# A change to a kernel

A Trainium2 kernel in raw Bass. Each change is traced through the code before it is run; then its result is given, and at the end why.

## The inputs

From the reference program:

~~~python
D_MODEL = 1024
BATCH = 1
SEQ = 512
DEPTH = 2
HEAD_DIM = 64
BLOCK = 128
A_HEADS = 8
A_KV = 2
WINDOW = 128
B_HEADS = 8
B_KV = 2
GRID_W = 64
C_WIDTH = 512
C_GROUPS = 4
C_GROUP_DIM = C_WIDTH // C_GROUPS
CHUNK = 128
N_BRANCH = 3
BRANCH_WIDTH = 512
ROPE_THETA = 10000.0
MEM_LEN = 256
X_HEADS = 4
X_HEAD_DIM = 128
X_WIDTH = X_HEADS * X_HEAD_DIM
D_FF = 2816
CONV_W = 3
ALPHA = (2 * DEPTH) ** 0.25
BETA = (8 * DEPTH) ** -0.25
LN_EPS = 1e-5
RMS_EPS = 1e-6
A_Q_W = A_HEADS * HEAD_DIM
A_KV_W = A_KV * HEAD_DIM
B_Q_W = B_HEADS * HEAD_DIM
B_KV_W = B_KV * HEAD_DIM
IN_SIZES = (A_Q_W, A_KV_W, A_KV_W, B_Q_W, B_KV_W, B_KV_W, 2 * C_WIDTH, N_BRANCH * D_MODEL)
D_IN = sum(IN_SIZES)
N_EVEN = (DEPTH + 1) // 2
N_ODD = DEPTH // 2
EPS = 1e-6
A_HEADS_2 = 4
A_WIDTH = D_MODEL // 2
HEAD_DIM_2 = A_WIDTH // A_HEADS_2
IDX_HEADS = 16
IDX_DIM = 64
TOPK_MAX = 256
Q_BLOCK = 128
ROPE_THETA_2 = 500000.0
POOL_WINDOWS = (2, 4, 8, 16)
B_WIDTH = D_MODEL - A_WIDTH
IN_AB = sum(AB_SIZES)
def setup_inputs(seed=0):
    out = dict(first_inputs(seed))
    for name, value in second_inputs(seed + 1).items():
        if name != "x":
            out[name + "_2"] = value
    return out
def setup_inputs(seed=0):
    import zlib
    import numpy as np
    out = dict(_drawn_inputs(seed))
    spreads = {}
    factors = {'b_gate': 3.674,
     'a_sink': 8.0,
     'b_q_gain': 8.0,
     'b_k_gain': 8.0,
     'c_ln_g': 7.98,
     'c_ln_b': 7.997,
     'c_bs': 8.0,
     'f_conv_b': 4.037,
     'norm_cross_2': 8.0,
     'norm_mem_2': 5.796,
     'a_q_norm_2': 8.0,
     'a_k_norm_2': 8.0,
     'conv_b_in_2': 5.536,
     'conv_dw_b_2': 3.269,
     'conv_ln_b_2': 6.31,
     'cross_q_norm_2': 8.0,
     'cross_k_norm_2': 8.0}
    for name, (base, spread) in spreads.items():
        noise = np.random.default_rng([zlib.crc32(name.encode()), seed]).standard_normal(out[name].shape)
        drawn = base * np.exp(spread * noise) if base else spread * noise
        out[name] = __import__('jax').numpy.asarray(drawn.astype(out[name].dtype))
    for name, factor in factors.items():
        out[name] = (out[name] * factor).astype(out[name].dtype)
    return out
~~~

## The kernel

This version passes the check below. Parts that the changes do not touch are left out, as marked.

~~~python
import numpy as np
import concourse.bass as bass
from concourse import mybir
from contextlib import ExitStack
F32 = mybir.dt.float32
F32R = mybir.dt.float32r
ALU = mybir.AluOpType
ACT = mybir.ActivationFunctionType
AX = mybir.AxisListType
S = 512
D = 1024
NT = 4
# ... lines 13 to 16 left out
RMS_EPS = 1e-6
# ... lines 18 to 41 left out
HEAD = 4
# ... lines 43 to 55 left out
class Events:
    def __init__(self, known, handles):
        self.known, self.handles = known, handles
        self.at, self.n = {}, dict.fromkeys(SEMS, 0)
    def up(self, sem, *names, by=1):
        self.n[sem] += by
        for name in names:
            assert name not in self.at, name
            self.at[name] = (sem, self.n[sem])
        return self.handles[sem], by
# ... lines 66 to 72 left out
class Engine:
    def __init__(self, e):
        self.e, self.seen = e, {}
    def wait_ge(self, handle, value):
        if value and self.seen.get(str(handle), 0) < value:
            self.seen[str(handle)] = value
            if self.e is not DRY:
                self.e.wait_ge(handle, value)
# ... lines 81 to 87 left out
class Gemm:
    def __init__(self, si, kind, tag, nk, pieces, op, orient, nout, gain=None, per=None, width=S, base=0):
        self.si, self.kind, self.tag, self.nk, self.pieces, self.op = si, kind, tag, nk, tuple(pieces), op
        self.orient, self.nout, self.gain, self.width, self.base = orient, nout, gain, width, base
        self.cols = sum(p[3] - p[2] for p in self.pieces)
        self.per = per or max(1, 1024 // self.cols)
        self.nu = -(-nk // self.per)
        self.unit, self.grp = {}, []
# ... lines 96 to 105 stand in the diff
    while live:
        for item in list(live):
            for _ in range(item[1]):
                try:
                    next(item[0])
                except StopIteration:
                    live.remove(item)
                    break
# ... lines 114 to 122 left out
def beside(main, *others):
    for _ in main:
        for g, r in others:
            for _ in range(r):
                next(g, None)
def chain(*fs):
    for f in fs:
        yield from f()
class Script:
    def __init__(self, total):
        self.total = total
# ... lines 134 to 140 stand in the diff
        self.items.append(item)
    def take(self):
        b, before = self.free.pop(0)
        self.bank.append(b)
        self.prev.append(before)
        return len(self.bank) - 1
    def give(self, g):
        self.free.append((self.bank[g], g))
# ... lines 149 to 157 left out
    def gemm(self, G, evac, head=False, tail=None):
        G.grp = [self.take() for _ in range(G.nout)]
        outs = list(range(G.nout))
        steps, q = [], min(HEAD, G.nu)
        if head:
            groups = [((0,), (0, 1)), ((1,), (2, 3))] if G.orient == "F" else [((t,), (t,)) for t in range(NT)]
            for n, (part, tiles) in enumerate(groups):
                if n == 0:
                    steps.append(("turn", tiles[-1]))
                for u in range(q):
                    if u == max(0, q - (LEAD if G.orient == "F" else LEADT)) and n + 1 < len(groups):
                        steps.append(("turn", groups[n + 1][1][-1]))
                    steps.append((u, outs, part[0]) if G.orient == "F" else (u, [part[0]], None))
            steps += [(u, outs, None) for u in range(q, G.nu)]
        elif tail is not None:
            q = min(TAIL, G.nu)
            steps += [(u, outs, None) for u in range(G.nu - q)]
            for t in range(NT):
                steps += [(u, [t], None) for u in range(G.nu - q, G.nu)]
# ... lines 177 to 182 stand in the diff
                self.turn_upto(s[1])
# ... lines 184 to 189 stand in the diff
            if u not in G.unit:
                gain = None if G.gain is None else (G.gain[0], G.gain[1] + ks[0])
                G.unit[u] = self.use((ks[0], len(ks), G.pieces, gain))
# ... lines 193 to 200 left out
    def ev(self, G):
        def evac(o):
            self.add("ev", G, o)
            self.give(G.grp[o])
        return evac
    def step_rest(self, n=1):
        for _ in range(n):
            if self.rest:
                kind, si, t = self.rest.pop(0)
                if kind == "norm":
# ... lines 211 to 216 stand in the diff
    def close(self, si, t):
        self.add("ev", self.last_res, t)
        self.give(self.last_res.grp[t])
        self.norm(si, t)
    def turn_x(self, si, t):
        for j in (0, 4):
            g = self.take()
# ... lines 224 to 230 left out
    def residual(self, si, name, idx, nk, op, norm=True, first=True, base=0):
        for hf in range(2):
# ... lines 233 to 239 left out
            def tail(t):
                if t < 2:
                    self.close(si, t)
                elif t == 2:
                    self.turn_x(si, 0)
                else:
                    late = [("norm", si, 2), ("turn", si, 2), ("norm", si, 3)] if si in (2, 5) else \
# ... lines 247 to 256 stand in the diff
                self.give(g)
            if 2 <= i <= n + 1:
                g = self.take()
                self.add("pt", A, i - 2, g)
                self.give(g)
            if later and later[0][0] < i:
                later.pop(0)[1]()
            if 3 <= i <= n + 2:
                j = i - 3
                t, q = A.items[j]
                if q % A.per == 0:
                    grp[t, q // A.per] = self.take()
                g = grp[t, q // A.per]
                self.add("pv", A, j, g)
                if q % A.per == A.per - 1:
                    self.add("on", A, j, g, no)
                    self.give(g)
                    later.append((i + 1, lambda t=t, c=q // A.per, no=no: put(t, c, no)))
# ... lines 275 to 280 stand in the diff
            self.add("oput", A, t, c, no, g)
            self.give(g)
        return f
# ... lines 284 to 302 left out
    def mixer1(self, l):
        si = 3 * l
        flag = set()
        self.add("mix_loads", l)
        def proj(br, c0):
            G = Gemm(si, "qk", (l, br), 8, (("w_in", l, c0, c0 + 512),), "x", "T", 4)
            yield from self.gemm(G, self.ev(G), head=br == "A" and l > 0)
            G = Gemm(si, "kv", (l, br), 8, (("w_in", l, c0 + 512, c0 + 768),), "x", "T", 4)
            yield from self.gemm(G, self.ev(G))
            flag.add("got" + br)
# ... lines 313 to 335 left out
        def prologue(br):
            for t in range(NT):
                if br == "B":
                    self.add("head_norm", l, t)
                self.add("rope", l, br, t)
                for _ in range(2 if br == "B" else 1):
                    yield
                for part in range(2):
                    g = self.take()
                    self.add("qk_turn", l, br, t, part, g)
                    self.give(g)
# ... lines 347 to 364 left out
        pb = projB()
# ... lines 366 to 378 left out
    def cross1(self, l):
        si = 3 * l + CROSS
        self.add("gb_loads", si)
        G = Gemm(si, "xk", l, 8, (("x_wkv", l, 0, 512),), "mem", "F", 4, width=256)
        self.step_rest()
        for _ in self.gemm(G, self.ev(G)):
            self.step_rest()
        G = Gemm(si, "xv", l, 8, (("x_wkv", l, 512, 1024),), "mem", "T", 2)
        for _ in self.gemm(G, self.ev(G)):
            self.step_rest()
# ... lines 389 to 395 stand in the diff
        if one:
            self.add("gb_loads", si)
        up, down = ("f_w_up", "f_w_down") if one else (None, "ffn_w_down_2")
# ... lines 399 to 412 left out
    def mixer2(self):
        si = MIXER2
        gain = ("n_mix", 0)
        n_iq, n_ik, n_q = [0, 0], [0], [0, 0]
        done = set()
        scored = {}
        def part(kind, tag, c0, c1, orient="T", per=None, head=False, count=None):
# ... lines 420 to 492 left out
        def prologue():
            for which in range(2):
                while n_q[which] < NT:
                    yield
                for t in range(NT):
                    self.add("mq_norm", which, t)
                    yield
                    g = self.take()
                    self.add("mq_turn", which, t, g)
                    self.give(g)
                pro.add(which)
        def pools():
            for c, win in enumerate(POOL_W):
                self.add("pool_sum", c)
                for _ in range(c + 1):
                    yield
                self.add("pool_out", c)
                yield
                g = self.take()
                self.add("pool_mm", c, g)
                yield
                yield
                self.add("pool_ev", c, g)
                self.give(g)
# ... lines 517 to 523 stand in the diff
            if mem and n == 0:
                self.add("mem2_load", si + 1)
            if mem and n == 4:
                self.add("mem2_split", si + 1)
    def convmod(self):
        si = CONVMOD
        gain = ("n_mix", 8)
        ready = set()
        def proj():
            for m in (0, 2, 4, 6):
                pieces = (("conv_w_in_2", 0, 1024 + m * 128, 1024 + m * 128 + 256),
                          ("conv_w_in_2", 0, m * 128, m * 128 + 256))
                G = Gemm(si, "cin", m, 8, pieces, "x", "F", 4, gain=gain)
                ev = self.ev(G)
                def evac(o, m=m, ev=ev):
                    ev(o)
                    if o >= 2:
                        ready.add(m + o - 2)
                yield from self.gemm(G, evac, head=m == 0)
            for q, m in enumerate(PEC):
                self.add("conv_pe_split", m, q)
                g = self.take()
                for j in range(31):
                    self.add("conv_pe", m, q, j, g)
                    if j % 4 == 3:
                        yield
                self.add("conv_pe_ev", m, g)
                self.give(g)
# ... lines 552 to 562 left out
        def conv_pool(m):
# ... lines 564 to 586 left out
    def cross2(self, l):
        si = 6 + 3 * l + CROSS
        got = [0] * 4
        gm, gx = ("n_mem", l * 8), ("n_cross", l * 8)
        self.add("c2_loads", l)
        def proj(j, name, cg, op, n, gain):
            G = Gemm(si, "craw", (l, j), 8, ((name, l, cg * 512, cg * 512 + 512),), op, "T", n, gain=gain)
            ev = self.ev(G)
            def evac(o):
# ... lines 596 to 623 stand in the diff
        self.ins, self.out = ins, out
        self.parked = nc.dram_tensor("park", (S, D), F32, kind="Internal").ap()
        sb = lambda n, s, d=F32: ctx.enter_context(nc.sbuf_tensor(n, s, d))
        self.x = sb("x", [128, NT, D])
# ... lines 628 to 633 left out
        self.st = sb("st", [128, 320])
        self.ar = sb("ar", [128, NU])
        self.bk = [ctx.enter_context(nc.psum_tensor(f"bk{i}", [128, 512], F32)) for i in range(8)]
# ... lines 637 to 663 left out
        self.mrs = self.st[:, 248:250]
# ... lines 665 to 671 left out
        self.sc = t4(u(6656, 2048))
# ... lines 673 to 695 left out
        self.craws = [t4(u(q, 2048)) for q in (8192, 10240)]
        self.cq2 = u(12288, 512)
        self.cgain = [u(12800, 256), u(13056, 256)]
        self.pb = {"A": u(6656, 1152), "B": u(6656, 1536), "X": u(6144, 768), "M": self.gbf[:, 0:1536],
                   "C": u(8192, 768)}
# ... lines 701 to 703 left out
        self.scale = {"A": 0.125, "B": 0.125, "X": 128 ** -0.5, "M": 128 ** -0.5, "C": 256 ** -0.5}
        self.nm, self.sm, self.e8 = self.st[:, 128:160], self.st[:, 160:192], self.st[:, 192:200]
# ... lines 706 to 710 left out
        return self.cst[:, a:a + n]
    def p(self, name, i=0, n=None):
        a, m = PAR[name]
# ... lines 714 to 719 stand in the diff
        return self.ob[A.name[0]][:, (no % 2) * 512:(no % 2) * 512 + 512]
    def pbuf(self, A, i):
        k0, k1 = A.keys(A.items[i][0])
        return self.pb[A.name[0]][:, (i % 3) * A.wide:(i % 3) * A.wide + (k1 - k0) * 128]
    def ptbuf(self, A, i):
        k0, k1 = A.keys(A.items[i][0])
        return self.pt[A.name[0]][:, (i % 2) * A.wide:(i % 2) * A.wide + (k1 - k0) * 128]
# ... lines 727 to 730 left out
def rope_views(m, br, t):
# ... lines 732 to 735 left out
    src, dst = v(m.qk3[br][:, t, :]), v(m.ro[br][t % 2])
# ... lines 737 to 739 left out
def tensor_program(m, sc, ev, pe):
    ident = m.c("ident")
    bk = m.bk
# ... lines 743 to 809 left out
    def turn_x(si, t, j, g):
        ps = begin(g)
        pe.wait_ge(*ev["d_cst"])
        src = m.slot(si, t) if si >= 5 else m.x[:, t, :]
# ... lines 814 to 817 left out
    def qk_turn(l, br, t, part, g):
        ps = begin(g)
        pe.wait_ge(*ev["d_cst"])
        src = m.kd[br][t % 2] if part else m.ro[br][t % 2]
# ... lines 822 to 830 left out
    def qk(A, i, g):
        ps = begin(g)
        t, h = A.items[i]
        k0, k1 = A.keys(t)
# ... lines 835 to 860 left out
        ps = begin(g)
        pe.wait_ge(*ev["d_cst"])
        pe.wait_ge(*ev["exp", A.name, i])
        src = m.pbuf(A, i)
# ... lines 865 to 868 left out
    def pv(A, i, g):
        ps = bk[sc.bank[g]]
# ... lines 871 to 873 left out
        k0, k1 = A.keys(t)
        name, l = A.name
        pe.wait_ge(*ev["pT", A.name, i])
        src = m.ptbuf(A, i)
# ... lines 878 to 893 left out
    def oput(A, t, c, no, g):
        ps = begin(g)
        pe.wait_ge(*ev["d_cst"])
        pe.wait_ge(*ev["ob", A.name, no])
        src = m.obuf(A, no)
# ... lines 899 to 902 left out
        ps = begin(g)
# ... lines 904 to 909 left out
        ps = begin(g)
# ... lines 911 to 916 left out
        ps = begin(g)
# ... lines 918 to 921 left out
        ps = begin(g)
# ... lines 923 to 930 left out
        ps = begin(g)
# ... lines 932 to 937 left out
        ps = begin(g)
# ... lines 939 to 942 left out
        ps = bk[sc.bank[g]]
# ... lines 944 to 956 left out
        ps = begin(g)
# ... lines 958 to 962 left out
    def conv_var(g):
        ps = begin(g)
# ... lines 965 to 968 left out
    def conv_col(g):
        ps = begin(g)
        pe.wait_ge(*ev["conv_var"])
# ... lines 972 to 974 left out
    def conv_rs(g):
        ps = begin(g)
        pe.wait_ge(*ev["conv_spread"])
        for t in range(NT):
            i = pe.e.transpose(ps[:, tile(t)], m.cvar[:, tile(t)], ident)
        i.then_inc(*ev.up("pe_at", ("grp", g)))
# ... lines 981 to 987 stand in the diff
    does = dict(mm=mm, turn_x=turn_x, qk_turn=qk_turn, qk=qk, pt=pt, pv=pv, oput=oput, chunk=chunk, iq_turn=iq_turn,
                ik_turn=ik_turn, score=score, mq_turn=mq_turn, pool_mm=pool_mm, conv_pe=conv_pe, conv_mean=conv_mean,
                conv_var=conv_var, conv_col=conv_col, conv_rs=conv_rs, c_turn=c_turn)
    for kind, *args in sc.items:
        if kind in does:
            does[kind](*args)
def scalar_program(m, sc, ev, act):
    bk = m.bk
    def psum(g):
        act.wait_ge(*ev["grp", g])
        return bk[sc.bank[g]]
    def four(ps, n=4):
# ... lines 1000 to 1004 left out
    def split(j):
        k0, nk, pieces, gain = sc.units[j]
# ... lines 1007 to 1021 left out
        ps = psum(g)
        act.e.activation(m.xh[:, j:j + 4, tile(t)], four(ps), ACT.Copy).then_inc(*ev.up("x_hi", ("xs_hi", si, t, j)))
    def rms(si, t):
        ss, rs = m.st[:, 240 + t:241 + t], m.st[:, 244 + t:245 + t]
# ... lines 1026 to 1061 left out
    def qk_turn(l, br, t, part, g):
        if t % 2 == 0:
            return
        ps = psum(g)
# ... lines 1066 to 1070 left out
        act.e.activation(dst[:, 0:n, tile(t)], four(ps, n), ACT.Copy) \
            .then_inc(*ev.up("act_ev", ("free", g), ("qT", l, br, t, part)))
    def qk(A, i, g):
        t, h = A.items[i]
        k0, k1 = A.keys(t)
        ci = i % 32
        nm, sm = m.nm[:, ci:ci + 1], m.sm[:, ci:ci + 1]
        pb = m.pbuf(A, i)
        act.wait_ge(*ev["nm", A.name, i])
        if A.name[0] in "AM":
            act.e.activation(pb, pb, ACT.Exp, bias=nm, scale=1.0, accum_out=sm) \
                .then_inc(*ev.up("act_ev", ("exp", A.name, i)))
# ... lines 1083 to 1090 stand in the diff
        ps = psum(g)
        if i >= 2:
            act.wait_ge(*ev["pv", A.name, i - 2])
        dst = m.ptbuf(A, i)
        act.e.activation(dst, ps[:, 0:dst.shape[-1]], ACT.Copy) \
            .then_inc(*ev.up("act_ev", ("pT", A.name, i), ("free", g)))
    def on(A, j, g, no):
        if A.name[0] == "A":
            act.wait_ge(*ev["sink_add", A.name, no])
            act.e.activation(m.e8, m.e8, ACT.Exp, bias=0.0, scale=1.0) \
                .then_inc(*ev.up("act_ev", ("sink_exp", A.name, no)))
    def oput(A, t, c, no, g):
        ps = psum(g)
# ... lines 1104 to 1106 left out
    def chunk(l, c, g):
        act.wait_ge(*ev["chunk_m", l, c])
        act.e.activation(m.ah[:, 8 + c, :], m.mt[c % 2], ACT.Copy).then_inc(*ev.up("x_hi", ("chunk_hi", l, c)))
    def evac(G, o):
        g = G.grp[o]
        done = ("free", g)
# ... lines 1113 to 1122 left out
        elif G.kind in ("u", "v"):
# ... lines 1124 to 1140 left out
        elif G.kind in ("xk", "xv", "xq") and o % 2:
# ... lines 1142 to 1144 left out
        elif G.kind == "up1":
# ... lines 1146 to 1151 left out
            act.e.activation(b, ps[:, :], ACT.Identity, bias=m.p("conv_b", l * 44 + f, 1),
                             scale=m.p("conv_k", l * 132 + 44 + f, 1)).then_inc(*ev.up("act_ev", ("tap1", G.si, m0, o)))
# ... lines 1154 to 1163 left out
        elif G.kind == "up2":
# ... lines 1165 to 1172 left out
            else:
                f = m0 + o - 2
                act.wait_ge(*ev["prod", G.si, f])
                act.e.activation(m.ah[:, f % 12, :], b, ACT.Copy).then_inc(*ev.up("x_hi", ("hid_hi", G.si, f)))
        elif G.kind == "iq":
            act.e.activation(m.iqs[G.tag][:, o, :], psum(g)[:, :], ACT.Copy) \
                .then_inc(*ev.up("act_ev", done, ("iq", G.tag, o)))
        elif G.kind == "mq":
            act.wait_ge(*ev["causal", 3])
            act.e.activation(m.mraws[G.tag][:, o, :], psum(g)[:, :], ACT.Copy) \
                .then_inc(*ev.up("act_ev", done, ("mq", G.tag, o)))
        elif G.kind in ("mv", "mu"):
            dst = m.mvt[:, o, :] if G.kind == "mv" else m.mraws[0][:, o, :]
            act.e.activation(dst, psum(g)[:, :], ACT.Copy).then_inc(*ev.up("act_ev", done, (G.kind, o)))
        elif G.kind == "cin" and o < 2:
            m0 = G.tag
            ps = psum(g)
            act.wait_ge(*ev["hbc"])
            if m0 >= 4:
# ... lines 1192 to 1201 stand in the diff
                .then_inc(*ev.up("act_ev", ("free", g), ("iqT", cg, t)))
    def ik_turn(t, g):
        act.e.activation(m.ikT[:, tile(t)], psum(g)[:, 0:128], ACT.Copy) \
            .then_inc(*ev.up("act_ev", ("free", g), ("ikT", t)))
    def score(t, h, g, n):
        w = (t + 1) * 128
        ps = psum(g)
        if n >= 3:
            act.wait_ge(*ev["acc", n - 3])
        act.e.activation(m.rl[n % 3][:, 0:w], ps[:, 0:w], ACT.Relu, bias=0.0, scale=1.0) \
            .then_inc(*ev.up("act_ev", ("free", g), ("relu", n)))
    def mq_norm(which, t):
        act.wait_ge(*ev["mq", which, t])
        if which or t:
            act.wait_ge(*ev[("mq_red", which, t - 1) if t else ("mq_red", 0, 3)])
        act.e.activation(m.msq, m.mraws[which][:, t, :], ACT.Square, bias=0.0, scale=1.0) \
            .then_inc(*ev.up("act_ev", ("mq_sq", which, t)))
# ... lines 1219 to 1221 left out
    def pool_ev(c, g):
# ... lines 1223 to 1225 left out
    def conv_pool0(ch):
        act.wait_ge(*ev["hT", ch])
        act.wait_ge(*ev["conv_zero"])
        act.e.activation(m.y[:, ch, :], m.hT[:, ch, 30:542], ACT.Identity, bias=m.p("dw_b", ch, 1),
                         scale=m.p("dw_w", ch * 31 + 30, 1)).then_inc(*ev.up("act_ev", ("conv_pool0", ch)))
    def conv_pool(ch, j):
# ... lines 1232 to 1250 left out
    def conv_pe_ev(ch, g):
        act.e.activation(m.y[:, ch, :], psum(g)[:, :], ACT.Identity, bias=m.p("dw_b", ch, 1), scale=1.0) \
            .then_inc(*ev.up("act_ev", ("free", g), ("conv_y", ch)))
    def conv_var(g):
        for ch in range(8):
# ... lines 1256 to 1258 left out
            act.e.activation(m.csq[ch % 3], m.y[:, ch, :], ACT.Square, bias=0.0, scale=1.0) \
                .then_inc(*ev.up("act_ev", ("conv_sq", ch)))
    def conv_out(ch):
        act.wait_ge(*ev["conv_norm", ch])
        act.e.activation(m.y[:, ch, :], m.y[:, ch, :], ACT.Silu, bias=m.p("cln_b", ch, 1), scale=m.p("cln_g", ch, 1)) \
# ... lines 1264 to 1275 stand in the diff
            act.e.activation(dst, four(psum(g)), ACT.Copy).then_inc(*ev.up("act_ev", ("free", g), ("cT", l, j, t)))
    does = dict(xt=xt, split=split, turn_x=turn_x, rms=rms, merged=merged, mem_load=mem_load, mem2_split=mem2_split,
# ... lines 1278 to 1284 stand in the diff
def vector_program(m, sc, ev, dve):
    bk = m.bk
    def psum(g):
        dve.wait_ge(*ev["grp", g])
        return bk[sc.bank[g]]
    def four(ps, n=4):
        return ps[:, 0:n * 128].rearrange("p (j c) -> p j c", j=n)
    def heads(a, n):
        return a.rearrange("p (h d) -> p h d", h=n)
    def own():
        dve.wait_ge(*ev.now("dve_ev"))
# ... lines 1296 to 1300 left out
    def split(j):
        k0, nk, pieces, gain = sc.units[j]
# ... lines 1303 to 1317 left out
        ps = bk[sc.bank[g]]
# ... lines 1319 to 1321 left out
    def ln(si, t):
        x, st = m.x[:, t, :], m.st[:, t * 16:t * 16 + 12]
# ... lines 1324 to 1330 left out
        dve.e.scalar_tensor_tensor(x, x, mv[:, 0:1], m.gb[:, 0, :], ALU.subtract, ALU.mult).then_inc(*ev.up("dve_ev"))
# ... lines 1332 to 1347 left out
    def head_norm(l, t):
        ss, v = m.st[:, 64 + t * 10:64 + t * 10 + 10], heads(m.qk3["B"][:, t, :], 10)
# ... lines 1350 to 1355 left out
    def rope(l, br, t):
        x1, x2, d1, _, tmp, cos, sin = rope_views(m, br, t)
# ... lines 1358 to 1365 left out
        dve.e.tensor_tensor(tmp[1], x2, sin, ALU.mult).then_inc(*ev.up("dve_ev"))
# ... lines 1367 to 1369 left out
        dve.e.tensor_tensor(d1, tmp[0], tmp[1], ALU.subtract).then_inc(*ev.up("dve_ev", ("rope_v", l, br, t)))
# ... lines 1371 to 1373 left out
        ps = psum(g)
# ... lines 1375 to 1381 left out
    def qk(A, i, g):
        t, h = A.items[i]
        name, l = A.name
        k0, k1 = A.keys(t)
        w = (k1 - k0) * 128
        nm = m.nm[:, i % 32:i % 32 + 1]
        ps = psum(g)
        scale = m.scale[name]
        if name in "AM":
# ... lines 1391 to 1401 left out
            dve.e.tensor_tensor_reduce(m.pbuf(A, i), ps[:, 0:w], mask, scale, init, ALU.add, ALU.max, nm) \
                .then_inc(*ev.up("dve_ev", ("free", g)))
            own()
            dve.e.tensor_scalar(nm, nm, -1.0, None, ALU.mult).then_inc(*ev.up("dve_ev", ("nm", A.name, i)))
# ... lines 1406 to 1411 stand in the diff
            return
        ps = psum(g)
# ... lines 1414 to 1416 left out
        dve.e.tensor_copy(dst, ps[:, 0:dst.shape[-1]]).then_inc(*ev.up("dve_ev", ("pT", A.name, i), ("free", g)))
    def on(A, j, g, no):
        c0 = (j - A.per + 1) % 32
        nm, sm = m.nm[:, c0:c0 + A.per], m.sm[:, c0:c0 + A.per]
        if A.name[0] == "A":
            own()
            dve.e.tensor_tensor(m.e8, m.sink, nm, ALU.add).then_inc(*ev.up("dve_ev", ("sink_add", A.name, no)))
            dve.wait_ge(*ev["exp", A.name, j])
            dve.wait_ge(*ev["sink_exp", A.name, no])
            dve.e.tensor_tensor(sm, sm, m.e8, ALU.add).then_inc(*ev.up("dve_ev"))
            own()
        else:
            dve.wait_ge(*ev["exp", A.name, j])
# ... lines 1430 to 1442 left out
    def chunk_ln(l, t):
        st, mv, rs = (m.st[:, 64 + t * 16 + a:64 + t * 16 + b] for a, b in ((0, 6), (6, 8), (8, 9)))
# ... lines 1445 to 1451 left out
        dve.e.scalar_tensor_tensor(x, x, mv[:, 0:1], m.lg, ALU.subtract, ALU.mult).then_inc(*ev.up("dve_ev"))
# ... lines 1453 to 1455 left out
        dve.e.scalar_tensor_tensor(x, x, rs, m.lb, ALU.mult, ALU.add).then_inc(*ev.up("dve_ev", ("chunk_ln", l, t)))
    def chunk(l, c, g):
        mt = m.mt[c % 2]
        ps = psum(g)
# ... lines 1460 to 1466 left out
        dve.e.tensor_tensor(mt, mt, m.uT[:, c, :], ALU.mult).then_inc(*ev.up("dve_ev", ("chunk_m", l, c)))
# ... lines 1468 to 1470 left out
    def evac(G, o):
        g = G.grp[o]
        done = ("free", g)
# ... lines 1474 to 1485 left out
                dve.e.tensor_tensor(xs, xs, ps[:, :], ALU.add).then_inc(*ev.up("dve_ev", done, name))
# ... lines 1487 to 1491 left out
            dve.e.tensor_copy(m.qk3[br][:, o, 0:512], psum(g)[:, :]).then_inc(*ev.up("dve_ev", done, ("qk", l, br, o)))
# ... lines 1493 to 1496 left out
            dve.e.tensor_copy(m.v3[br][:, o, :], ps[:, 128:256]).then_inc(*ev.up("dve_ev", done, ("kv", l, br, o)))
# ... lines 1498 to 1511 left out
        elif G.kind in ("xk", "xv", "xq") and o % 2 == 0:
            dst = {"xk": m.xkT, "xv": m.xvm, "xq": m.xqT}[G.kind][:, o, :]
            dve.e.tensor_copy(dst, psum(g)[:, 0:dst.shape[-1]]).then_inc(*ev.up("dve_ev", done, (G.kind, G.tag, o)))
# ... lines 1515 to 1543 left out
            dve.e.tensor_tensor(b, b, ps[:, :], ALU.mult).then_inc(*ev.up("dve_ev", done, ("prod", G.si, f)))
# ... lines 1545 to 1547 left out
        elif G.kind == "ik":
            ps = psum(g)
            dve.e.tensor_scalar(m.iw[:, o, :], ps[:, 0:16], 1.0 / 32.0, None, ALU.mult)
            dve.e.tensor_copy(m.ik[:, o, :], ps[:, 16:80]).then_inc(*ev.up("dve_ev", done, ("ik", o)))
        elif G.kind == "cin":
# ... lines 1553 to 1556 left out
                dve.e.tensor_scalar(th, th, 0.5, 0.5, ALU.mult, ALU.add).then_inc(*ev.up("dve_ev", ("th_half", f)))
            else:
                ps = psum(g)
                dve.wait_ge(*ev["th_half", f])
                dve.e.scalar_tensor_tensor(m.hT[:, f, 30:542], ps[:, :], m.p("cv_bin", f, 1), th, ALU.add, ALU.mult) \
                    .then_inc(*ev.up("dve_ev", done, ("hT", f)))
# ... lines 1563 to 1571 stand in the diff
            dve.wait_ge(*ev["mrs", G.si])
            dve.e.tensor_scalar(m.cvm[:, o, cg * 512:cg * 512 + 512], ps[:, :], m.mrs[:, o:o + 1], None, ALU.mult) \
                .then_inc(*ev.up("dve_ev", done, ("cval", l, cg, o)))
    def rope_in_place(src, nh, half, cs, t, scratch, *names):
        cos = m.c("cos" + cs)[:, t * half:t * half + half].unsqueeze(1).broadcast_to([128, nh, half])
        sin = m.c("sin" + cs)[:, t * half:t * half + half].unsqueeze(1).broadcast_to([128, nh, half])
        v, n = heads(src, nh), nh * half
# ... lines 1579 to 1585 left out
        dve.e.tensor_tensor(q[3], x1, sin, ALU.mult).then_inc(*ev.up("dve_ev"))
        own()
        dve.e.tensor_tensor(x1, q[0], q[1], ALU.subtract)
        dve.e.tensor_tensor(x2, q[2], q[3], ALU.add).then_inc(*ev.up("dve_ev", *names))
# ... lines 1590 to 1609 left out
            dve.e.tensor_scalar(s, r, wv, None, ALU.mult).then_inc(*ev.up("dve_ev", ("acc", n)))
        else:
            dve.e.scalar_tensor_tensor(s, r, wv, s, ALU.mult, ALU.add).then_inc(*ev.up("dve_ev", ("acc", n)))
# ... lines 1613 to 1626 left out
        dve.e.tensor_scalar(s, s, -2.0e38, BIG, ALU.is_gt, ALU.mult).then_inc(*ev.up("dve_ev", ("picked", t)))
    def mq_norm(which, t):
        ss, raw = m.st[:, 64 + t * 4:64 + t * 4 + 4], m.mraws[which][:, t, :]
        dve.wait_ge(*ev["mq_sq", which, t])
        dve.e.tensor_reduce(ss, heads(m.msq, 4), AX.X, ALU.add).then_inc(*ev.up("dve_ev", ("mq_red", which, t)))
# ... lines 1632 to 1644 left out
        dve.e.tensor_copy(m.pu[0][:, 16:528], m.mraws[0][:, c, :]).then_inc(*ev.up("dve_ev"))
# ... lines 1646 to 1648 left out
            dve.e.tensor_tensor(d[:, 16:528], s[:, 16:528], s[:, 16 - sh:528 - sh], ALU.add).then_inc(*ev.up("dve_ev"))
# ... lines 1650 to 1661 left out
    def pool_ev(c, g):
        d = m.pu[(c + 2) % 2][:, 16:528]
        ps = psum(g)
# ... lines 1665 to 1697 left out
        ps = psum(g)
        dve.e.tensor_scalar(m.cmu, ps[:, :], 1.0 / D, None, ALU.mult).then_inc(*ev.up("dve_ev", ("free", g)))
    def conv_var(g):
# ... lines 1701 to 1704 left out
        ps = psum(g)
        dve.e.tensor_scalar(m.cvar, ps[:, :], 1.0 / D, RMS_EPS, ALU.mult, ALU.add) \
            .then_inc(*ev.up("dve_ev", "conv_var", ("free", g)))
    def conv_col(g):
        ps = psum(g)
        dve.e.tensor_copy(m.ctot[:, 0:4], four(ps)[:, :, 0]).then_inc(*ev.up("dve_ev", "conv_cols", ("free", g)))
# ... lines 1711 to 1713 left out
    def conv_rs(g):
        dve.e.tensor_copy(m.crs, psum(g)[:, :]).then_inc(*ev.up("dve_ev", ("free", g)))
    def conv_out(ch):
        own()
        dve.e.tensor_tensor(m.y[:, ch, :], m.y[:, ch, :], m.crs, ALU.mult).then_inc(*ev.up("dve_ev", ("conv_norm", ch)))
        dve.wait_ge(*ev["conv_out_hi", ch])
# ... lines 1720 to 1732 stand in the diff
            dve.e.tensor_copy(dst, four(psum(g))).then_inc(*ev.up("dve_ev", ("free", g), ("cT", l, j, t)))
    does = dict(xt=xt, split=split, turn_x=turn_x, ln=ln, merged=merged, mem_load=mem_split, mem2_split=mem_split,
                mix_loads=mix_loads, head_norm=head_norm, rope=rope, qk_turn=qk_turn, qk=qk, pt=pt, on=on, oput=oput,
                chunk_ln=chunk_ln, chunk=chunk, ev=evac, iq_rope=iq_rope, iq_turn=iq_turn, ik_rope=ik_rope,
                score=score, causal=causal, pick=pick, picked=picked, mq_norm=mq_norm, pool_sum=pool_sum,
                pool_out=pool_out, pool_ev=pool_ev, conv_start=conv_start, conv0=conv0, conv=conv,
                conv_pe_split=conv_pe_split, conv_pe=conv_pe, conv_mean=conv_mean, conv_var=conv_var,
                conv_col=conv_col, conv_rs=conv_rs, conv_out=conv_out, c_norm=c_norm, c_turn=c_turn)
    for kind, *args in sc.items:
        if kind in does:
            does[kind](*args)
def gpsimd_program(m, sc, ev, pool):
    def own():
        pool.wait_ge(*ev.now("pool_ev"))
    def heads(a, n):
        return a.rearrange("p (h d) -> p h d", h=n)
    def rstd(out, var, scale, eps, *names):
        pool.wait_ge(*ev["d_cst"])
        pool.e.tensor_scalar(out, var, scale, eps, ALU.mult, ALU.add).then_inc(*ev.up("pool_ev"))
        own()
        pool.e.tensor_tensor(out, out, m.c("pw")[:, 0:out.shape[-1]], ALU.pow).then_inc(*ev.up("pool_ev", *names))
# ... lines 1754 to 1760 left out
    def head_norm(l, t):
        ss = m.st[:, 64 + t * 10:64 + t * 10 + 10]
# ... lines 1763 to 1772 left out
    def rope(l, br, t):
        x1, x2, _, d2, tmp, cos, sin = rope_views(m, br, t)
# ... lines 1775 to 1780 left out
        pool.e.tensor_tensor(tmp[3], x1, sin, ALU.mult).then_inc(*ev.up("pool_ev"))
# ... lines 1782 to 1784 left out
        pool.e.tensor_tensor(d2, tmp[2], tmp[3], ALU.add).then_inc(*ev.up("pool_ev", ("rope_g", l, br, t)))
# ... lines 1786 to 1791 left out
        pool.e.tensor_copy(m.kd[br][t % 2].rearrange("p (k w d) -> p k w d", k=2, w=2),
                           kv.unsqueeze(2).broadcast_to([128, 2, 2, 64])).then_inc(*ev.up("pool_ev", ("kd", l, br, t)))
    def chunk_ln(l, t):
        a = 64 + t * 16
# ... lines 1796 to 1801 stand in the diff
        ch = mgp * 4 + o
        pool.wait_ge(*ev["merge", l, n, mgp, o])
        pool.wait_ge(*ev["mg", l, n - 1, ch])
        pool.e.tensor_tensor(m.mg[:, ch, :], m.mg[:, ch, :], m.tms[((n - 1) * 8 + ch) % 2], ALU.add) \
            .then_inc(*ev.up("pool_ev", ("mg", l, n, ch)))
# ... lines 1807 to 1810 left out
    def mq_norm(which, t):
        ss, v = m.st[:, 64 + t * 4:64 + t * 4 + 4], heads(m.mraws[which][:, t, :], 4)
        pool.wait_ge(*ev["mq_red", which, t])
        rstd(ss, ss, 1.0 / 128, RMS_EPS, ("mq_rs", which, t))
        pool.wait_ge(*ev["mq_scaled", which, t])
        pool.wait_ge(*ev["d_gain", ("M", 0), which])
        pool.e.tensor_tensor(v, v, m.mgain[which].unsqueeze(1).broadcast_to([128, 4, 128]), ALU.mult) \
            .then_inc(*ev.up("pool_ev", ("mq_gain", which, t)))
    def conv_pool(ch, j):
# ... lines 1820 to 1822 left out
        pool.e.tensor_tensor(m.y[:, ch, :], m.y[:, ch, :], m.ctp[j % 3], ALU.add) \
            .then_inc(*ev.up("pool_ev", ("conv_pool", ch, j), *([("conv_y", ch)] if j == 29 else [])))
    def conv_col(g):
# ... lines 1826 to 1843 stand in the diff
def sync_program(m, sc, ev, sp):
    ins = m.ins
    def weights(j):
        if j < len(sc.units):
            _, nk, pieces, _ = sc.units[j]
# ... lines 1849 to 1896 left out
    def back(l):
        sp.wait_ge(*ev["merged", 3 * l, 7])
        src = m.parked if l else ins["x"]
# ... lines 1900 to 1940 left out
        if kind in does:
            does[kind](*args)
def emit(nc, ins, out, sc):
    with ExitStack() as ctx:
        m = Mem(nc, ctx, ins, out)
        programs = [tensor_program, vector_program, scalar_program, gpsimd_program, sync_program]
        ev = Events(None, dict.fromkeys(SEMS))
        for f in programs:
            f(m, sc, ev, Engine(DRY))
        ev = Events(ev.at, {name: ctx.enter_context(nc.semaphore(name)) for name in SEMS})
        block = ctx.enter_context(nc.Block())
        @block.tensor
        def _(eng):
            tensor_program(m, sc, ev, Engine(eng))
        @block.vector
        def _(eng):
# ... lines 1957 to 1968 left out
    def put(name, a):
        at, n = CST[name]
        c[:, at:at + n] = a
# ... lines 1972 to 2011 left out
    def put(name, m):
        at, n = PAR[name]
        par[:, at:at + n] = m
# ... lines 2015 to 2031 left out
    for j, (k0, nk, pieces, _) in enumerate(plan):
# ... lines 2033 to 2049 left out
def kernel(**inputs):
# ... lines 2051 to 2053 left out
    sc = Script(len(Script(None).units))
    arrays = lay_out(inputs, sc.units)
    nc = _bacc.Bacc("TRN2", target_bir_lowering=False, num_devices=1, dynamic_dma_scratch_size=1024)
    ins = {k: nc.dram_tensor("in_" + k, v.shape, _mybir.dt.float32, kind="ExternalInput").ap()
# ... lines 2058 to 2062 left out
~~~

## The check

Each version is built for the chip and then run in the instruction-level simulator with its race detector on. The run must end, and the outputs must be finite and agree with the reference within bounds. A version can fail by a data race, a semaphore race, a deadlock, NaN or inf, wrong values, a read of memory that it has not written, or a refusal by the build. The simulator fills memory that was never written with NaN and refuses most reads of bytes that still belong to an earlier tile.

## Change 1, to the kernel above

~~~diff
--- before.py
+++ after.py
@@ -96,10 +96,11 @@
     def ks(self, u):
         return range(u * self.per, min(self.nk, u * self.per + self.per))
 class Att:
-    def __init__(self, name, si, nh, dv, wide, keys):
+    def __init__(self, name, si, nh, dv, wide, keys, group=None):
         self.name, self.si, self.nh, self.dv, self.wide, self.keys = name, si, nh, dv, wide, keys
         self.per = 512 // dv
-        self.items = [(t, q) for t in range(NT) for q in range(nh)]
+        group = group or nh
+        self.items = [(t, c * group + q) for c in range(nh // group) for t in range(NT) for q in range(group)]
         self.no = {}
 def drive(*gens):
     live = [[g, r] for g, r in gens]
@@ -134,7 +135,7 @@
         self.items, self.units, self.bank, self.prev = [], [], [], []
         self.free = [(i, None) for i in range(8)]
         self.split = self.rel = 0
-        self.rest = []
+        self.rest, self.held = [], []
         self.last_gate, self.last_branch, self.conv_g = {}, {}, None
         self.build()
     def add(self, *item):
@@ -177,6 +178,9 @@
                 steps.append(("tail", t))
         else:
             steps = [(u, outs, None) for u in range(G.nu)]
+        if self.held:
+            steps[0:2] = [(0, outs[:2], None), ("held", None), (0, outs[2:-1], None), (1, outs[:-1], None),
+                          (0, outs[-1:], None), (1, outs[-1:], None)]
         last = {s[0]: j for j, s in enumerate(steps)}
         for j, s in enumerate(steps):
             if s[0] == "turn":
@@ -184,6 +188,10 @@
                 continue
             if s[0] == "tail":
                 tail(s[1])
+                continue
+            if s[0] == "held":
+                while self.held:
+                    self.held.pop(0)()
                 continue
             u, os_, part = s
             ks = G.ks(u)
@@ -211,6 +219,12 @@
                     self.close(si, t)
                 else:
                     self.turn_x(si, t)
+    def rests(self):
+        while self.rest:
+            if self.rest[0][0] == "turn" and self.rest[0][2] >= 2:
+                yield
+            self.step_rest()
+            yield
     def turn_upto(self, t):
         while any(kind == "turn" and tt <= t for kind, _, tt in self.rest):
             self.step_rest()
@@ -247,10 +261,10 @@
                         [("norm", si, 2), ("norm", si, 3), ("turn", si, 2)]
                     self.rest = [("turn", si, 1)] + late + [("turn", si, 3)]
             yield from self.gemm(G, None, tail=tail)
-    def attend(self, A, put):
+    def attend(self, A, put, hold=False):
         n = len(A.items)
         grp, later, no = {}, [], 0
-        for i in range(n + 5):
+        for i in range(n + (3 if hold else 5)):
             if i < n:
                 g = self.take()
                 self.add("qk", A, i, g)
@@ -275,6 +289,7 @@
                     A.no[t, q // A.per] = no
                     no += 1
             yield
+        self.held = [f for _, f in later]
     def put(self, A):
         def f(t, c, no):
             g = self.take()
@@ -389,7 +404,7 @@
         G = Gemm(si, "xq", l, 8, (("x_wq", l, 0, 512),), "x", "F", 4)
         drive((self.gemm(G, self.ev(G)), 1))
         A = Att(("X", l), si, 4, 128, 256, lambda t: (0, 2))
-        drive((self.attend(A, self.put(A)), 1))
+        drive((self.attend(A, self.put(A), True), 1))
         drive((self.residual(si, "x_wo", l, 4, "att"), 1))
     def ffn(self, si, l):
         one = si < 6
@@ -517,7 +532,7 @@
                 yield
         drive((project(), 1), (prologue(), 1), (chooser, 2))
         A = Att(("M", 0), si, 4, 128, 512, lambda t: (0, t + 1))
-        drive((self.attend(A, self.put(A)), 1), (pools(), 1))
+        drive((self.attend(A, self.put(A), True), 1), (pools(), 1))
         self.resid2(si, "w_out_ab_2", 0, "m2", True)
     def resid2(self, si, name, idx, op, mem):
         for n, _ in enumerate(self.residual(si, name, idx, 8, op)):
@@ -596,28 +611,41 @@
                 ev(o)
                 got[j] += 1
             return self.gemm(G, evac)
-        def prologue(j, n):
-            for t in range(n):
+        def keys(j):
+            for t in range(2):
                 while got[j] <= t:
                     yield
                 self.add("c_norm", l, j, t)
-                yield
-                g = self.take()
-                self.add("c_turn", l, j, t, g)
-                self.give(g)
+            for _ in range(3):
+                yield
+            for t in range(2):
+                turn(j, t)
+                yield
+        def queries(j):
+            for t in range(NT):
+                while got[j] <= t:
+                    yield
+                turn(j, t)
+                yield
+        def turn(j, t):
+            g = self.take()
+            self.add("c_turn", l, j, t, g)
+            self.give(g)
         def values(cg):
             G = Gemm(si, "cval", (l, cg), 8, (("cross_wv_2", l, cg * 512, cg * 512 + 512),), "mem", "T", 2, gain=gm)
             return self.gemm(G, self.ev(G))
-        self.step_rest()
-        for _ in proj(0, "cross_wk_2", 0, "mem", 2, gm):
-            self.step_rest()
-        drive((proj(1, "cross_wk_2", 1, "mem", 2, gm), 1), (prologue(0, 2), 1))
+        def memory():
+            yield from proj(0, "cross_wk_2", 0, "mem", 2, gm)
+            yield from proj(1, "cross_wk_2", 1, "mem", 2, gm)
+            yield from values(0)
+        both = chain(lambda: keys(0), lambda: keys(1))
+        beside(memory(), (both, 1), (self.rests(), 1))
         self.turn_upto(NT)
-        drive((proj(2, "cross_wq_2", 0, "x", 4, gx), 1), (prologue(1, 2), 1))
-        drive((proj(3, "cross_wq_2", 1, "x", 4, gx), 1), (prologue(2, 4), 1))
-        drive((chain(lambda: values(0), lambda: values(1)), 2), (prologue(3, 4), 1))
-        A = Att(("C", l), si, 4, 256, 256, lambda t: (0, 2))
-        drive((self.attend(A, self.put(A)), 1))
+        drive((proj(2, "cross_wq_2", 0, "x", 4, gx), 1), (both, 1))
+        drive((proj(3, "cross_wq_2", 1, "x", 4, gx), 1), (queries(2), 1))
+        drive((values(1), 1), (queries(3), 1))
+        A = Att(("C", l), si, 4, 256, 256, lambda t: (0, 2), group=2)
+        drive((self.attend(A, self.put(A), True), 1))
         self.resid2(si, "cross_wo_2", l, "att2", False)
 class Mem:
     def __init__(self, nc, ctx, ins, out):
@@ -714,6 +742,12 @@
         return self.par[:, a + i:a + (m if n is None else i + n)]
     def slot(self, si, t):
         return self.u(12288 + 1024 * (t % 2), 1024) if si == 5 else self.gb[:, t % 2, :]
+    def crms(self, j, t):
+        a = 66 + 2 * (4 * j + t)
+        return self.st[:, a:a + 2]
+    def crow(self, A, i):
+        t, h = A.items[i]
+        return self.crms(2 + h // 2, t)[:, h % 2:h % 2 + 1]
     def gain(self, G, k):
         return self.p(G.gain[0], G.gain[1] + k, 1)
     def obuf(self, A, no):
@@ -981,7 +1015,7 @@
     def c_turn(l, j, t, g):
         ps = begin(g)
         pe.wait_ge(*ev["d_cst"])
-        pe.wait_ge(*ev["c_norm", l, j, t])
+        pe.wait_ge(*ev["c_norm" if j < 2 else "craw", l, j, t])
         for q in range(4):
             i = pe.e.transpose(ps[:, tile(q)], m.craws[j % 2][:, t, tile(q)], ident)
         i.then_inc(*ev.up("pe_at", ("grp", g), ("c_turned", l, j, t)))
@@ -1083,8 +1117,8 @@
             return
         if i >= 3:
             act.wait_ge(*ev["p_turned", A.name, i - 3])
-        act.e.activation(pb, bk[sc.bank[g]][:, 0:(k1 - k0) * 128], ACT.Exp, bias=nm, scale=m.scale[A.name[0]],
-                         accum_out=sm).then_inc(*ev.up("act_ev", ("exp", A.name, i), ("free", g)))
+        scale = m.crow(A, i) if A.name[0] == "C" else m.scale[A.name[0]]
+        act.e.activation(pb, bk[sc.bank[g]][:, 0:(k1 - k0) * 128], ACT.Exp, bias=nm, scale=scale, accum_out=sm).then_inc(*ev.up("act_ev", ("exp", A.name, i), ("free", g)))
     def pt(A, i, g):
         if i % 2 == 0:
             return
@@ -1192,10 +1226,23 @@
                 act.wait_ge(*ev["hT", m0 - 4 + o])
             act.e.activation(m.th[(m0 + o) % 4], ps[:, :], ACT.Tanh, bias=m.hbc[:, m0 + o:m0 + o + 1], scale=0.5) \
                 .then_inc(*ev.up("act_ev", done, ("th", m0 + o)))
-        elif G.kind == "craw" and G.tag[1] >= 2:
+        elif G.kind == "craw":
             l, j = G.tag
-            act.e.activation(m.craws[j % 2][:, o, :], psum(g)[:, :], ACT.Copy) \
-                .then_inc(*ev.up("act_ev", done, ("craw", l, j, o)))
+            ps, ss = psum(g), m.crms(j, o)
+            if j < 2:
+                act.wait_ge(*ev["mrs", G.si])
+            scale = m.mrs[:, o:o + 1] if j < 2 else 1.0
+            a, b = slice(0, 256), slice(256, 512)
+            act.e.activation(m.cq2[:, a], ps[:, a], ACT.Square, bias=0.0, scale=scale, accum_out=ss[:, 0:1])
+            if j < 2 or o % 2 == 0:
+                act.wait_ge(*ev["craw", l, j, o])
+                act.e.activation(m.cq2[:, b], ps[:, b], ACT.Square, bias=0.0, scale=scale, accum_out=ss[:, 1:2]) \
+                    .then_inc(*ev.up("act_ev", done, ("c_sq", l, j, o)))
+            else:
+                act.e.activation(m.cq2[:, b], ps[:, b], ACT.Square, bias=0.0, scale=scale, accum_out=ss[:, 1:2]) \
+                    .then_inc(*ev.up("act_ev", ("c_sq", l, j, o)))
+                act.e.activation(m.craws[j % 2][:, o, :], ps[:, :], ACT.Copy) \
+                    .then_inc(*ev.up("act_ev", done, ("craw", l, j, o)))
     def iq_turn(cg, t, g):
         if t % 2:
             act.e.activation(m.iqT[:, cg * 4:cg * 4 + 4, tile(t)], four(psum(g)), ACT.Copy) \
@@ -1264,12 +1311,6 @@
             .then_inc(*ev.up("act_ev", ("conv_silu", ch)))
         act.wait_ge(*ev["conv_silu", ch])
         act.e.activation(m.ah[:, ch, :], m.y[:, ch, :], ACT.Copy).then_inc(*ev.up("x_hi", ("conv_out_hi", ch)))
-    def c_norm(l, j, t):
-        act.wait_ge(*ev["craw", l, j, t])
-        if j or t:
-            act.wait_ge(*ev[("c_red", l, j, t - 1) if t else ("c_red", l, j - 1, 1 if j <= 2 else 3)])
-        act.e.activation(m.cq2, m.craws[j % 2][:, t, :], ACT.Square, bias=0.0, scale=1.0) \
-            .then_inc(*ev.up("act_ev", ("c_sq", l, j, t)))
     def c_turn(l, j, t, g):
         if t % 2:
             dst = (m.ckT if j < 2 else m.cqT)[:, (j % 2) * 4:(j % 2) * 4 + 4, tile(t)]
@@ -1278,7 +1319,7 @@
                 head_norm=head_norm, qk_turn=qk_turn, qk=qk, pt=pt, on=on, oput=oput, chunk=chunk, ev=evac,
                 iq_turn=iq_turn, ik_turn=ik_turn, score=score, mq_norm=mq_norm, mq_turn=mq_turn, pool_ev=pool_ev,
                 conv_pool0=conv_pool0, conv_pool=conv_pool, conv_pe_split=conv_pe_split, conv_pe=conv_pe,
-                conv_pe_ev=conv_pe_ev, conv_var=conv_var, conv_out=conv_out, c_norm=c_norm, c_turn=c_turn)
+                conv_pe_ev=conv_pe_ev, conv_var=conv_var, conv_out=conv_out, c_turn=c_turn)
     for kind, *args in sc.items:
         if kind in does:
             does[kind](*args)
@@ -1406,6 +1447,11 @@
             return
         dve.e.tensor_reduce(nm, ps[:, 0:w], AX.X, ALU.max).then_inc(*ev.up("dve_ev"))
         own()
+        if name == "C":
+            dve.wait_ge(*ev["c_rs", l, 2 + h // 2, t])
+            dve.e.scalar_tensor_tensor(nm, nm, -1.0, m.crow(A, i), ALU.mult, ALU.mult) \
+                .then_inc(*ev.up("dve_ev", ("nm", A.name, i)))
+            return
         dve.e.tensor_scalar(nm, nm, -scale, None, ALU.mult).then_inc(*ev.up("dve_ev", ("nm", A.name, i)))
     def pt(A, i, g):
         if i % 2:
@@ -1563,9 +1609,18 @@
         elif G.kind == "craw" and G.tag[1] < 2:
             l, j = G.tag
             ps = psum(g)
+            if j == 0 and o == 0:
+                for q in range(2):
+                    dve.wait_ge(*ev["d_gain", ("C", l), q])
+                dve.e.tensor_tensor(m.cgain[1], m.cgain[1], m.cgain[0], ALU.mult).then_inc(*ev.up("dve_ev"))
+                own()
             dve.wait_ge(*ev["mrs", G.si])
-            dve.e.tensor_scalar(m.craws[j][:, o, :], ps[:, :], m.mrs[:, o:o + 1], None, ALU.mult) \
-                .then_inc(*ev.up("dve_ev", done, ("craw", l, j, o)))
+            dve.e.scalar_tensor_tensor(heads(m.craws[j][:, o, :], 2), heads(ps[:, :], 2), m.mrs[:, o:o + 1],
+                                       m.cgain[1].unsqueeze(1).broadcast_to([128, 2, 256]), ALU.mult, ALU.mult) \
+                .then_inc(*ev.up("dve_ev", ("craw", l, j, o)))
+        elif G.kind == "craw" and o % 2 == 0:
+            l, j = G.tag
+            dve.e.tensor_copy(m.craws[j % 2][:, o, :], psum(g)[:, :]).then_inc(*ev.up("dve_ev", ("craw", l, j, o)))
         elif G.kind == "cval":
             l, cg = G.tag
             ps = psum(g)
@@ -1720,13 +1775,11 @@
         dve.e.tensor_tensor(m.al[:, ch, :], m.y[:, ch, :], m.ah[:, ch, :].bitcast(F32), ALU.subtract) \
             .then_inc(*ev.up("x_lo", ("conv_out", ch)))
     def c_norm(l, j, t):
-        a = 66 + 2 * (4 * j + t)
-        ss, raw = m.st[:, a:a + 2], heads(m.craws[j % 2][:, t, :], 2)
-        dve.wait_ge(*ev["c_sq", l, j, t])
-        dve.e.tensor_reduce(ss, heads(m.cq2, 2), AX.X, ALU.add).then_inc(*ev.up("dve_ev", ("c_red", l, j, t)))
+        raw = heads(m.craws[j][:, t, :], 2)
         dve.wait_ge(*ev["c_rs", l, j, t])
-        dve.e.tensor_tensor(raw, raw, ss.unsqueeze(2).broadcast_to([128, 2, 256]), ALU.mult) \
-            .then_inc(*ev.up("dve_ev", ("c_scaled", l, j, t)))
+        own()
+        dve.e.tensor_tensor(raw, raw, m.crms(j, t).unsqueeze(2).broadcast_to([128, 2, 256]), ALU.mult) \
+            .then_inc(*ev.up("dve_ev", ("c_norm", l, j, t)))
     def c_turn(l, j, t, g):
         if t % 2 == 0:
             dst = (m.ckT if j < 2 else m.cqT)[:, (j % 2) * 4:(j % 2) * 4 + 4, tile(t)]
@@ -1796,6 +1849,12 @@
         pool.wait_ge(*ev["ck_mv", l, t])
         rstd(m.st[:, a + 8:a + 9], m.st[:, a + 7:a + 8], 1.0, LN_EPS, ("ck_rs", l, t))
     def evac(G, o):
+        if G.kind == "craw":
+            l, j = G.tag
+            ss = m.crms(j, o)
+            pool.wait_ge(*ev["c_sq", l, j, o])
+            rstd(ss, ss, *((1.0 / 256, RMS_EPS) if j < 2 else (1.0, 256 * RMS_EPS)), ("c_rs", l, j, o))
+            return
         if G.kind != "merge" or G.tag[1] == 0:
             return
         l, n, mgp = G.tag
@@ -1826,18 +1885,8 @@
         pool.wait_ge(*ev["conv_cols"])
         pool.e.tensor_tensor(m.ctot[:, 0:4], m.ctot[:, 0:4], m.c("pw")[:, 0:4], ALU.pow) \
             .then_inc(*ev.up("pool_ev", "conv_root"))
-    def c_norm(l, j, t):
-        a = 66 + 2 * (4 * j + t)
-        ss, v = m.st[:, a:a + 2], heads(m.craws[j % 2][:, t, :], 2)
-        which = 1 if j < 2 else 0
-        pool.wait_ge(*ev["c_red", l, j, t])
-        rstd(ss, ss, 1.0 / 256, RMS_EPS, ("c_rs", l, j, t))
-        pool.wait_ge(*ev["c_scaled", l, j, t])
-        pool.wait_ge(*ev["d_gain", ("C", l), which])
-        pool.e.tensor_tensor(v, v, m.cgain[which].unsqueeze(1).broadcast_to([128, 2, 256]), ALU.mult) \
-            .then_inc(*ev.up("pool_ev", ("c_norm", l, j, t)))
     does = dict(ln=ln, rms=rms, head_norm=head_norm, rope=rope, chunk_ln=chunk_ln, ev=evac, mem2_split=mem2_split,
-                mq_norm=mq_norm, conv_pool=conv_pool, conv_col=conv_col, c_norm=c_norm)
+                mq_norm=mq_norm, conv_pool=conv_pool, conv_col=conv_col)
     for kind, *args in sc.items:
         if kind in does:
             does[kind](*args)
~~~

### Trace

1. The hunks, in order.
- `Att`: optional `group` reorders `items`; only "C" passes `group=2`.
- `Script`: new list `held`.
- `gemm`: with `held` non-empty, two steps become six, one being `("held", None)`, which runs the held calls.
- `rests()`: generator around `step_rest`.
- `attend`: `hold` ends the loop at n+3; leftover `later` goes to `held`.
- `cross1`, `mixer2`, `cross2`: `hold=True`.
- `cross2`: `prologue` becomes `keys`, `queries`, `turn`, `memory`; `values(0)` moves earlier.
- `crms` (columns of `st`), `crow`.
- PE `c_turn`: waits on `craw` for j ≥ 2.
- ACT `qk`: pointer scale for "C".
- ACT `evac` "craw": two Squares into `cq2` with `accum_out`, bank release, `c_sq`.
- ACT `c_norm` removed.
- DVE `qk`: `nm` times `crow`, waits `c_rs`.
- DVE `evac` "craw": `cgain[1] *= cgain[0]`, new multiply, copy for even o.
- DVE `c_norm` shortened.
- POOL `evac` runs `rstd`; POOL `c_norm` removed.

2. Arithmetic. Queries stay raw. `rstd(ss, ss, 1.0, 256 * RMS_EPS)` gives (Σq²+256ε)^(-1/2) = rs_q/16, and 1/16 is `256 ** -0.5`, the old "C" scale. Keys receive mrs × g_q × g_k at evacuation and rs_k in `c_norm`; ACT squares `ps` scaled by `mrs` without gain, the same sum as before. The scale is positive, so `nm` = −max × scale still bounds the exponent at 0. `crow` for h = 3, t = 2 gives `crms(3, 2)[:, 1]`, second head of the second query group. The highest column is 66 + 2×15 + 1 = 97, below `nm` at 128. The values agree.

3. Item order for "C": n = 16, per = 512/256 = 2, items (0,0),(0,1),(1,0),(1,1),…,(3,1),(0,2),…,(3,3). A pair stays adjacent, so `q % A.per` and `c0 = (j - A.per + 1) % 32` hold. The mapping survives.

4. Held puts. An `on` at trip i appends key i+1, popped when `later[0][0] < i`, at i+2. With n = 16 the last trip is 18. For "C" the `on`s fall at trips 4, 6, …, 16, 18; the one from 16 pops at 18 before the new append; only the last is held. For "X" and "M" (per 4) they fall at 6, 10, 14, 18, again one held: tile 3. In the residual gemm (outputs per token tile) steps (0, [0,1]), (0, [2]), (1, [0,1,2]) leave tile 3 alone, and (0, [3]), (1, [3]) follow the held put. Banks: four taken by `G.grp`, all attention banks given back, so the put's `take` finds one of four. `last` is built after the splice. The waits in `mm` are left out.

5. PSUM bank at "craw" evacuation, j < 2 or even o. DVE does `psum(g)`, which waits `("grp", g)`, then reads `ps` and raises `("craw", l, j, o)`. ACT does:
`ps, ss = psum(g), m.crms(j, o)`, waits `mrs` for keys, then
`act.e.activation(m.cq2[:, a], ps[:, a], ACT.Square, ...)`, and only afterwards `act.wait_ge(*ev["craw", l, j, o])`.
Is the first Square ordered with the DVE read of that bank? For l = 0, j = 0, o = 0 both engines wait on the same two events, `grp` and `mrs`, and nothing else links them. DVE never waits on ACT here. ACT reads columns 0:256 while DVE reads 0:512, all 128 partitions, one bank. The Trainium skill, "PSUM — Partial Sum Buffer", states that two engines on one bank and quadrant at once raise a collision error, reads against reads included, with wrong data for the readers. The same holds for (j=0,o=1), (1,0), (1,1), (2,0), (2,2), (3,0), (3,2). The printed `qk` differs: ACT waits `nm`, raised after DVE's read. No line closes this pair. Whether the detector counts two reads as a conflict the Trainium skill does not say.

6. Bank release. The second Square follows the `craw` wait and carries `done`, so PE's reuse comes after both readers. For odd o, j ≥ 2, ACT alone reads and the Copy carries `done`. `("free", g)` is raised once in each branch.

7. `cq2` on ACT. Trip o writes halves a and b; trip o+1 writes them again with no wait on `act_ev`. The removed code ordered this through `c_red`. Nobody reads `cq2` now, and the queue is strict FIFO by the same page; this is a write after write on dead data. The chain through DVE does not cover it. It is a second unsynchronised pair, harmless to values.

8. `ss[:, 0:1]`. The first Square has no increment; POOL waits `c_sq`, carried by the second Square on the same FIFO queue. The passing code leans on this form in DVE "ik". POOL's `rstd` has `own()` between its two operations. In layer 1 ACT rewrites the `crms` columns that layer 0's Exp and DVE `qk` read; the whole residual and FFN, with PE waits on both engines, lie between.

9. `crow` reads. DVE waits `c_rs`; ACT's Exp waits `nm`, raised after that wait, so it is ordered through DVE.

10. `cgain`. DVE waits both `d_gain` events, multiplies in place once per layer (j = 0, o = 0), then `own()`. The waits of `c2_loads` before reloading the gains for layer 1 are left out; the layers are far apart. Operands are SBUF tensors from partition 0, and the new `scalar_tensor_tensor` has one PSUM input: legal.

11. Reuse of `craws[0]` by j = 2. `keys(0)` runs beside `memory()`; its turns raise `c_turned`. The DVE copy for (2, 0) waits only on `grp`, and PE is past the transposes of (0,0), (0,1) if those items precede gemm 2's last matmul. `keys(0)` needs about seven trips after `got[0]` reaches 2; `memory()` has two further gemms and `drive` continues `both`. `keys(1)` ends within `drive` before gemm 3. `craws[0]` sits at 8192, as does `pb["C"]`; the first Exp follows `qk` on PE, which comes after all turns. Ordered through `grp`.

12. Deadlock. ACT waits `craw` from the same item on DVE; DVE `c_norm` waits `c_rs` from POOL, which waits `c_sq` from an earlier item. PE `c_turn` waits on earlier items, since `got[j]` rises only after `ev(o)`. `rests()` advances beside `memory()`, and `turn_upto(NT)` finishes the list before the "x" gemms. Every wait points back in item order, so no cycle forms. `c_red` and `c_scaled` have no printed reader left.

13. Weighing. Step 5 holds on every schedule: the first Square and the DVE read share a bank with no semaphore between them, first met at the key projection of layer 0 in `cross2`. The wait placed before only the second Square orders the release, not the first read. Step 7 ranks second. The open doubt is whether read against read is flagged; if neither pair is, steps 2 to 4 and 8 to 12 give a pass. The forecast is a data race as a PSUM bank conflict.

Verdict before the run: it fails with a data race (chance of passing: 42 in 100).

### Result

The version failed with a data race.

~~~text
PsumBankConflict: PSUM bank conflict (core 0): DVE READ(bk6) and the earlier Activation READ(bk6) both use PSUM bank 6, partitions 0-31, and nothing orders them: the earlier instruction is Activation instruction #1188 and engine DVE is only synchronized with Activation instructions through #1187.
Prior Instruction I-26920 : ACT Activation wait:S[mm]>=592 out=[dt.float32@ar_set+12288:[[14480, 128], [1, 256]], dt.float32@st_set+66:[[320, 128], [1, 1]]] in=[dt.float32@bk6_set:[[512, 128], [1, 256]], 0, dt.float32@st_set+248:[[320, 128], [1, 1]], 0] func=ActivationFunctionType.Square 
Current Instruction I-22126 : DVE TensorScalarPtr wait:S[pool_ev]>=202 out=[dt.float32@ar_set+8192:[[14480, 128], [1, 512]]] in=[dt.float32@bk6_set:[[512, 128], [1, 512]], dt.float32@st_set+248:[[320, 128], [1, 1]], dt.float32@ar_set+13056:[[14480, 128], [0, 2], [1, 256]]] op0=AluOpType.mult reverse0=False op1=AluOpType.mult reverse1=False apply_transpose=False is_tensor_scalar_addr=False is_scalar_tensor_tensor=True is_tensor_tensor_scan=False negate_second_output=False  update:S[dve_ev]++1
~~~

## Trying a fix

Step 5 found this fault: Activation #1188 is the first Square, reading `bk6` columns 0:256 into `cq2`; DVE's 512-column multiply into `craws[0]` is the other reader. The `craw` wait must precede both Squares. The patch also orders step 7's `cq2` rewrites, through the previous `c_sq`.

~~~diff
--- before.py
+++ after.py
@@ -1234,7 +1234,10 @@
             scale = m.mrs[:, o:o + 1] if j < 2 else 1.0
             a, b = slice(0, 256), slice(256, 512)
+            if j < 2 or o % 2 == 0:
+                act.wait_ge(*ev["craw", l, j, o])
+            if j or o:
+                act.wait_ge(*ev[("c_sq", l, j, o - 1) if o else ("c_sq", l, j - 1, 1 if j <= 2 else 3)])
             act.e.activation(m.cq2[:, a], ps[:, a], ACT.Square, bias=0.0, scale=scale, accum_out=ss[:, 0:1])
             if j < 2 or o % 2 == 0:
-                act.wait_ge(*ev["craw", l, j, o])
                 act.e.activation(m.cq2[:, b], ps[:, b], ACT.Square, bias=0.0, scale=scale, accum_out=ss[:, 1:2]) \
                     .then_inc(*ev.up("act_ev", done, ("c_sq", l, j, o)))
~~~

Both Squares now follow DVE's read of the bank, in all eight shared evacuations, and the second still releases it to PE. DVE raises `craw` without waiting for that item's Squares, and the `c_sq` wait points to an earlier ACT instruction, so neither wait closes a cycle. The first failure came at the first "craw" item, so the later reuse of `craws`, the gain reload and the held puts are untested. A pass is likelier than not. Chance of passing: 70 in 100.

The patched version passed the check.

The pass confirms that the `craw` wait before both Squares closes the bank overlap; the patched version was not run on a chip. The patch cures the fault and keeps the change. It gives up the overlap of ACT's first Square with DVE's read, and it also makes each item's Squares wait for the previous item's. "All eight shared evacuations" counts one layer. "Untested" is too broad for the held puts: by the `si` numbers and the `mem2_load` in `resid2`, those of `cross1` and `mixer2` come before the first "craw" item, so the first run had passed them, though its outputs were not compared; only those of `cross2` had not been reached. The `c_sq` wait was not tested alone, so it may be more order than needed; it leaves out the first "craw" item of layer 1.

## Why change 1 failed

The rule comes from the Trainium skill, "PSUM — Partial Sum Buffer": two engines must not touch one bank and quadrant at once, reads against reads included.

Before the change, the printed branches gave each "craw" bank one reader: DVE for j < 2, ACT otherwise. The squares read `craws` in SBUF.

A chip would be harmed when the reads overlap (not run): by that page, a collision error and wrong data.

The trace in hindsight. Step 5 decided it. One count in step 11 is wrong: by the printed `keys`, the second turn of `keys(0)` comes on the fifth trip after `got[0]` reaches 2, not about the seventh, and nothing rested on the difference. The result settles the doubt of steps 5 and 13: the detector flags a read against a read in one bank. Step 7's unordered rewrite of `cq2` is ordered within each layer in the patched version; whether it alone would fail was not run. Steps 4 and 10 rested partly on left-out lines. Step 8's reuse of the `crms` columns across layers and step 11's timing of `keys` against the gemms rested on estimates and unseen waits; the pass shows no fault there.

To carry over. When a change has a second engine touch a PSUM bank and quadrant, check that a wait orders each of its accesses, reads included, against those of the first engine, and not only the access that releases the bank. A shared wait on the matmul orders neither reader against the other.
